# A change to a kernel

A Trainium2 kernel in raw Bass. Each change is traced through the code before it is run; then its result is given, and at the end why.

## The inputs

From the reference program:

~~~python
D_MODEL = 1024
BATCH = 1
SEQ = 256
DEPTH = 1
HEAD_DIM = 64
FOX_HEADS = 8
NSA_HEADS = 8
NSA_GROUPS = 2
NSA_HPG = NSA_HEADS // NSA_GROUPS
BRANCH_WIDTH = 512
N_BRANCH = 2
N_NSA_BRANCH = 3
ROPE_DIM = HEAD_DIM // 4
ROPE_THETA = 500000.0
Q_BLOCK = 128
CMP_LEN = 32
CMP_STRIDE = 16
CMP_HIDDEN = 2 * HEAD_DIM
SLC_LEN = 64
SLC_TOP = 16
WINDOW = 512
FORGET_BIAS_INIT = 4.0
FORCED_SCORE = 1e9
NEG_INF = -1e30
PEER_HEADS = 8
N_KEYS = 128
N_EXPERTS = N_KEYS * N_KEYS
PEER_QDIM = 256
PEER_TOPK = 16
PEER_CHUNK = 128
RMS_EPS = 1e-6
KV_WIDTH = NSA_GROUPS * HEAD_DIM
IN_SPLITS = (BRANCH_WIDTH, BRANCH_WIDTH, BRANCH_WIDTH, FOX_HEADS, BRANCH_WIDTH,
             KV_WIDTH, KV_WIDTH, KV_WIDTH, KV_WIDTH, KV_WIDTH, KV_WIDTH,
             NSA_HEADS * N_NSA_BRANCH, N_BRANCH * D_MODEL)
D_IN = sum(IN_SPLITS)
DELTA_HEAD_DIM = 128
DELTA_WIDTH = D_MODEL // 2
N_DELTA_HEADS = DELTA_WIDTH // DELTA_HEAD_DIM
SHORT_CONV = 5
CHUNK = 64
POOL_WINDOWS = (2, 4, 8, 16)
def setup_inputs(seed=0):
    out = dict(first_inputs(seed))
    for name, value in second_inputs(seed + 1).items():
        if name != "x":
            out[name + "_2"] = value
    return out
def setup_inputs(seed=0):
    import zlib
    import numpy as np
    out = dict(_drawn_inputs(seed))
    spreads = {}
    factors = {'norm_mix': 4.918,
     'fox_f_bias': 16.986,
     'nsa_cmp_pos': 7.747,
     'norm_ffn': 17.191,
     'norm_mix_w_2': 3.113,
     'head_norm_w_2': 5.809,
     'pool_scale_2': 4.03,
     'norm_ffn_w_2': 4.252,
     'norm_final_w_2': 8.081}
    for name, (base, spread) in spreads.items():
        noise = np.random.default_rng([zlib.crc32(name.encode()), seed]).standard_normal(out[name].shape)
        drawn = base * np.exp(spread * noise) if base else spread * noise
        out[name] = __import__('jax').numpy.asarray(drawn.astype(out[name].dtype))
    for name, factor in factors.items():
        out[name] = (out[name] * factor).astype(out[name].dtype)
    return out
~~~

## The kernel

This version passes the check below. Parts that the changes do not touch are left out, as marked.

~~~python
import concourse.bass as bass
from concourse import mybir
from contextlib import ExitStack
F32 = mybir.dt.float32
F32R = mybir.dt.float32r
U32 = mybir.dt.uint32
ALU = mybir.AluOpType
ACT = mybir.ActivationFunctionType
AX = mybir.AxisListType
P = 128
D = 1024
KB = D // P
# ... lines 13 to 15 left out
PW = 2048
BANK = 512
DH = 64
HEADS = 8
NCMP, CMP_LEN, CMP_STRIDE = 15, 32, 16
# ... lines 21 to 28 left out
    def __init__(self, eng, sem, n=0):
        self.eng, self.sem, self.n = eng, sem, n
# ... lines 31 to 36 left out
        self.tile, self.at = tile, 0
# ... lines 38 to 59 left out
def build_kernel(nc, A, out, debug=None):
    ctx = ExitStack()
    with ctx:
        def sb(stack, name, shape, dt=F32):
            return stack.enter_context(nc.sbuf_tensor(name, shape, dt))
        stage_sems = []
        def lasting_sem(name):
            return ctx.enter_context(nc.semaphore(name))
        def sem(name):
            stage_sems.append(nc.alloc_semaphore(name))
            return stage_sems[-1]
# ... lines 71 to 75 left out
        ident = sb(ctx, "ident", [P, P])
# ... lines 77 to 79 left out
        ps = ctx.enter_context(nc.psum_tensor("ps", [P, 8, BANK], F32))
# ... lines 81 to 92 left out
        def dump(stage, pairs):
            if debug is None or debug[0] != stage:
                return False
            with nc.Block() as block:
                @block.sync
                def _(sync):
                    for n, t in enumerate(pairs):
                        sync.dma_start(debug[1][n], t).then_inc(stored, 16)
                    sync.wait_ge(stored, 16 * len(pairs))
            return True
        class T:
            pass
        T.nc, T.A, T.ctx, T.sb, T.sem, T.link, T.ps = nc, A, ctx, sb, sem, link, ps
        T.chain_act, T.chain_dve = chain_act, chain_dve
        T.ident, T.h, T.gains, T.ss = ident, h, gains, ss
        T.dump, T.out, T.arena = dump, out, arena
        T.ring1, T.ring2_sems = ring1, ring2_sems
        def stream1(g):
            return A["stream1"][g]
        T.stream1 = stream1
# ... lines 113 to 117 left out
        T.stream2 = stream2
        x_loaded = sem("x_loaded")
        with nc.Block() as block:
# ... lines 121 to 127 left out
            def _(act):
                act.dma_start(gains[:, :, :], A["gains"]).then_inc(consts_loaded, 16)
                act.dma_start(ident[:, :], A["ident"]).then_inc(consts_loaded, 16)
# ... lines 131 to 136 left out
        T.hT_stack = ExitStack()
        T.hT = sb(T.hT_stack, "hT", [P, KB, S])
# ... lines 139 to 144 left out
        T.hT = sb(ctx, "hT2", [P, KB, S])
# ... lines 146 to 148 left out
    T.parts = r("h_parts", (2, KB, S))
    T.w_parts = r("w_parts", (2, 2, HW))
def front(T, name, gain, ring, g0, groups, small, refill, xs=None):
    nc, ps, hT, h, ss = T.nc, T.ps, T.hT, T.h, T.ss
    sem = T.sem
# ... lines 154 to 158 left out
    per = 2 if ring.slots == RING1 else 1
    n_split = sum(g[1] for g in groups if g[0] == "F")
    stack = ExitStack()
# ... lines 162 to 165 left out
        for mode, pieces, dst, func in groups:
# ... lines 167 to 179 left out
    with nc.Block() as block:
# ... lines 181 to 184 left out
        def _(act):
# ... lines 186 to 189 left out
            def split_high(u, i):
# ... lines 191 to 193 left out
                nc.scalar.activation(parts_of(u)[0], raw(u), ACT.Copy).then_inc(w_high, 1)
# ... lines 195 to 197 left out
            for b in range(TB):
# ... lines 199 to 203 left out
                if n_split:
                    act.wait_ge(bank_free, 2 * (b + 1))
                    nc.scalar.activation(T.parts[:, 0, 2 * b:2 * b + 2, :], hT[:, 2 * b:2 * b + 2, :], ACT.Copy).then_inc(h_high, 1)
# ... lines 207 to 218 left out
        def _(dve):
# ... lines 220 to 226 left out
            def split_low(u, i):
                dve.wait_ge(w_high, i * 8 + (u + 1))
                high, low = parts_of(u)
                nc.vector.tensor_tensor(low, raw(u), high.bitcast(F32), ALU.subtract).then_inc(w_low, 1)
            if n_split:
                split_low(0, 0)
                split_low(1, 0)
                for b in range(TB):
                    dve.wait_ge(h_high, b + 1)
                    two = slice(2 * b, 2 * b + 2)
                    nc.vector.tensor_tensor(T.parts[:, 1, two, :], hT[:, two, :], T.parts[:, 0, two, :].bitcast(F32),
                                            ALU.subtract).then_inc(h_low, 1)
# ... lines 239 to 244 left out
        def _(pe):
# ... lines 246 to 256 left out
            def body(group, p, n, i):
                mode, bank = group[0], n % 4
                pe.wait_ge(bank_free, i * 4 + (KB + n - 3))
                for half in range(2):
# ... lines 261 to 273 left out
                    if per == 2:
                        ring.arrived(pe, g, i * 2)
                        w = raw(2 * n + half)
                        for t in range(NT):
                            at = t * S + half * P
# ... lines 279 to 301 left out
def mixer1(T):
    nc, A, ps, sem = T.nc, T.A, T.ps, T.sem
    stack = ExitStack()
    sb = lambda name, shape: T.sb(stack, name, shape)
    h, hT, ident, ring = T.h, T.hT, T.ident, T.ring1
# ... lines 307 to 360 left out
    with nc.Block() as block:
# ... lines 362 to 366 left out
        def _(pe):
# ... lines 368 to 374 left out
            for j in range(2):
                for lh in range(4):
# ... lines 377 to 379 left out
                    for ll in range(8):
                        for grp in range(2):
                            lo, at = DH * grp, 64 * grp + 32 * (ll % 2)
# ... lines 383 to 388 left out
            for j in range(2):
                pe.wait_ge(hsum_ready, j + 1)
                for grp in range(2):
                    for par in range(2):
                        at = 64 * grp + 32 * par
# ... lines 394 to 408 left out
        def _(act):
# ... lines 410 to 415 left out
            for j in range(2):
                act.wait_ge(ring.used, G_CMP + 4 * (j + 1))
                nc.scalar.activation(hsum[:, j, :], ps[:, 2 + j, 0:P], ACT.Copy).then_inc(hsum_ready, 1)
            for j in range(2):
                act.wait_ge(hid_ps, j + 1)
                for grp in range(2):
                    nc.scalar.activation(hid[:, j, grp, 0:NCMP], ps[:, 4 + j, 16 * grp:16 * grp + NCMP], ACT.Gelu).then_inc(hid_ready, 1)
# ... lines 423 to 468 left out
FOX, CMP, SLC, WIN = range(4)
def attention(T, stack, proj, vtok, gates, clog, kcmp, vcmp, causal, mask_cmp, sel8):
    nc, A, ps, sem = T.nc, T.A, T.ps, T.sem
# ... lines 472 to 489 left out
    with nc.Block() as block:
        @block.tensor
        def _(pe):
            def score(n):
# ... lines 494 to 497 left out
                rows = slice(t * P, (t + 1) * P)
# ... lines 499 to 511 left out
            def transposes(n):
# ... lines 513 to 517 left out
                for q in range(4):
                    for b in range(blocks):
                        cols = slice(0, NCMP) if kind == CMP else slice(b * P, (b + 1) * P)
                        rows = NCMP if kind == CMP else P
                        at = ps[0:rows, 4 + q // 2, (q % 2) * S + b * P:(q % 2) * S + (b + 1) * P]
                        last = nc.tensor.transpose(at, lg[:, n % LB, q, cols], T.ident[:, :])
                last.then_inc(pt_ps, 1)
            def values(n):
# ... lines 526 to 532 left out
                for q, (par, hp) in enumerate(slots):
                    hl = 2 * hp + par
                    dst = ps[DH * par:DH * (par + 1), 6 + hp, 0:P]
                    for b in range(blocks):
# ... lines 537 to 539 left out
                        rows = NCMP if kind == CMP else P
# ... lines 541 to 545 left out
        def _(dve):
            link = T.link(dve, "dve", T.chain_dve)
            def mask_max(n):
# ... lines 549 to 558 left out
                nc.vector.tensor_tensor(quad(x), sc(n)[:, :, :, 0:w],
                                        m.unsqueeze(1).unsqueeze(1).broadcast_to([P, 2, 2, w]), ALU.add).then_inc(masked, 1)
# ... lines 561 to 563 left out
            def normalise(n):
# ... lines 565 to 576 left out
                nc.vector.tensor_tensor(x, x, stat[:, n % LB, 3, :].unsqueeze(2).broadcast_to([P, 4, w]), ALU.mult).then_inc(p_ready, 1)
            stages(mask_max, normalise)
        @block.scalar
        def _(act):
# ... lines 581 to 588 left out
            def evacuate(n):
# ... lines 590 to 593 left out
                rows, blocks = (NCMP, 1) if kind == CMP else (P, t + 1)
                src = ps[0:rows, 4:6, :].rearrange("p c (q b s) -> p (c q) b s", q=2, b=2)[:, :, 0:blocks, :]
                nc.scalar.activation(pT[0:rows, n % 2, :, 0:blocks, :], src, ACT.Copy).then_inc(pt_sb, 1)
            def output(n):
                t, hg, kind = units[n]
                if kind in (FOX, WIN):
                    act.wait_ge(values_done, n + 1)
                    nc.scalar.activation(yT[:, kind == WIN, 2 * hg:2 * hg + 2, t * P:(t + 1) * P],
                                         ps[:, 6:8, 0:P], ACT.Copy).then_inc(out_sb, 1)
# ... lines 603 to 609 left out
    h, ident = T.h, T.ident
    with nc.Block() as block:
# ... lines 612 to 616 left out
        def _(pe):
# ... lines 618 to 630 left out
            for c in range(8):
# ... lines 632 to 634 left out
                for t in range(NT):
                    at = t * S + (c % 2) * P
# ... lines 637 to 673 left out
def peer(T):
    nc, A, ps, sem, ring = T.nc, T.A, T.ps, T.sem, T.ring1
    h, hT, ident = T.h, T.hT, T.ident
# ... lines 677 to 680 left out
    stack = ExitStack()
# ... lines 682 to 713 left out
    with nc.Block() as block:
# ... lines 715 to 738 left out
        def _(pool):
            def body(r, i, u):
                pool.wait_ge(early_high, u + 1)
                nc.gpsimd.tensor_tensor(early_part(r, 1), raw_early(r), early_part(r, 0).bitcast(F32),
                                        ALU.subtract).then_inc(early_low, 1)
# ... lines 744 to 768 left out
        def _(act):
            for b in range(8):
                t, n0 = b // 4, 4 * (b % 4)
                act.wait_ge(sc_ps, b + 1)
                nc.scalar.activation(sc[:, t, n0:n0 + 4, :], ps[:, b, :].rearrange("p (n k) -> p n k", n=4),
                                     ACT.Copy).then_inc(sc_sb, 1)
            def high(r, i):
                ring.arrived(act, G_EARLY + r, i * (E // 4))
                nc.scalar.activation(early_part(r, 0), raw_early(r), ACT.Copy).then_inc(early_high, 1)
# ... lines 778 to 793 left out
            for t in range(NT):
                act.wait_ge(key_ps, t + 1)
                nc.scalar.activation(keyT[:, :, t * P:(t + 1) * P], ps[:, t, 0:3 * P].rearrange("p (c s) -> p c s", c=3),
                                     ACT.Copy).then_inc(key_sb, 1)
        @block.vector
        def _(dve):
            link = T.link(dve, "dve", T.chain_dve)
            dve.wait_ge(iota_loaded, 16)
            for t in range(NT):
# ... lines 803 to 806 left out
                halves = v16[:, t, :, :].rearrange("p (h c) k -> p h c k", c=2)
                full = [P, HEADS, TOPK, TOPK]
                link(nc.vector.tensor_tensor(cand[:, :, :, :], halves[:, :, 0, :].unsqueeze(3).broadcast_to(full),
                                             halves[:, :, 1, :].unsqueeze(2).broadcast_to(full), ALU.add))
# ... lines 811 to 818 left out
                for c in range(2):
                    link(nc.vector.tensor_tensor(eq[:, :, :], abf[:, c, :].unsqueeze(2).broadcast_to([P, HK, TOPK]),
                                                 iota16[:, :].unsqueeze(1).broadcast_to([P, HK, TOPK]), ALU.is_equal))
                    by_head = eq[:, :, :].rearrange("p (h k) j -> p h k j", h=HEADS)
                    link(nc.vector.tensor_tensor(by_head, by_head, idx[:, :, c, :].unsqueeze(2).broadcast_to(full), ALU.mult))
# ... lines 824 to 826 left out
                nc.vector.tensor_tensor(w, top[:, t, :, :], top[:, t, :, 0:1].broadcast_to([P, HEADS, TOPK]),
                                        ALU.subtract).then_inc(w_sub, 1)
            for t in range(NT):
# ... lines 830 to 833 left out
                nc.vector.tensor_tensor(w, w, sm[:, t, :].unsqueeze(2).broadcast_to([P, HEADS, TOPK]),
                                        ALU.mult).then_inc(key_ready, 1)
    stack.close()
    if T.dump("keys", [keyT[:, :, :], hT[:, :, :]]):
# ... lines 838 to 845 left out
    with nc.Block() as block:
# ... lines 847 to 893 left out
        def _(act):
# ... lines 895 to 902 left out
            def out(n, r, i, first):
                act.wait_ge(wt_ps, i * 2 + (r + 1))
                w = ps[:, r, :].rearrange("p (s a) -> p s a", s=4)
                nc.scalar.activation(wt[:, 0:NFULL, bass.ds(n * 4, 4)].rearrange("p a s -> p s a"), w[:, :, 0:NFULL],
                                     ACT.Copy).then_inc(wt_sb, 1)
                if not first:
                    act.wait_ge(wl_used, i * 2 + (r - 1))
                nc.scalar.activation(wl[:, r, :, :], w[:, :, NFULL:], ACT.Copy).then_inc(wl_sb, 1)
# ... lines 911 to 929 left out
    if T.dump("wt", [wt]):
# ... lines 931 to 934 left out
    stack = ExitStack()
# ... lines 936 to 961 left out
    with nc.Block() as block:
# ... lines 963 to 978 left out
        def _(act):
            def u_high(r, turn):
                ring.arrived(act, G_PEER + 2 * (r % 2), turn)
                nc.scalar.activation(uh[:, r % 2, :], raw_u(r), ACT.Copy).then_inc(uh_ready, 1)
            def v_high(r, turn):
                ring.arrived(act, G_PEER + 2 * (r % 2) + 1, turn)
                nc.scalar.activation(vh[:, r % 2, :], raw_v(r), ACT.Copy).then_inc(vh_ready, 1)
            def activate(r, n):
# ... lines 987 to 989 left out
                nc.scalar.activation(ch[:, r % 2, :], coef[:, r % 2, :], ACT.Copy).then_inc(ch_ready, 1)
# ... lines 991 to 1005 left out
            def late_high(r, i, n):
                act.wait_ge(o_done, n - 1)
                ring.arrived(act, G_LATE + r, i)
                nc.scalar.activation(vh[:, r % 2, :], raw_late(r), ACT.Copy).then_inc(vh_ready, 1)
                nc.scalar.activation(ch[:, r % 2, :], late_coef(n), ACT.Copy).then_inc(ch_ready, 1)
            late(act, late_high)
        @block.vector
        def _(dve):
            def u_low(r, n):
                dve.wait_ge(uh_ready, n + 1)
                nc.vector.tensor_tensor(ul[:, r % 2, :], raw_u(r), uh[:, r % 2, :].bitcast(F32), ALU.subtract).then_inc(ul_ready, 1)
            def v_low(r, n):
                dve.wait_ge(vh_ready, n + 1)
                nc.vector.tensor_tensor(vl[:, r % 2, :], raw_v(r), vh[:, r % 2, :].bitcast(F32), ALU.subtract).then_inc(vl_ready, 1)
            def weigh(r, n):
# ... lines 1021 to 1024 left out
                nc.vector.tensor_tensor(cl[:, r % 2, :], c, ch[:, r % 2, :].bitcast(F32), ALU.subtract).then_inc(cl_ready, 1)
# ... lines 1026 to 1037 left out
            def late_low(r, i, n):
                dve.wait_ge(vh_ready, n + 1)
                nc.vector.tensor_tensor(vl[:, r % 2, :], raw_late(r), vh[:, r % 2, :].bitcast(F32), ALU.subtract).then_inc(vl_ready, 1)
                dve.wait_ge(ch_ready, n + 1)
                nc.vector.tensor_tensor(cl[:, r % 2, :], late_coef(n), ch[:, r % 2, :].bitcast(F32), ALU.subtract).then_inc(cl_ready, 1)
# ... lines 1043 to 1073 left out
    return T.dump("h2", [h[:, :, :]])
def norm_tokens(T, name, sync_extra=None, add_banks=False, store=None):
    nc, A, ps, sem, h, ss = T.nc, T.A, T.ps, T.sem, T.h, T.ss
    stack = ExitStack()
# ... lines 1078 to 1118 left out
DHEADS, DK, CH = 4, 128, 64
NU = NT * 2 * DHEADS
G2_OUT, G2_EXP = 10, 14
LEVELS = 6
def second_block(T):
    nc, A, ps, sem = T.nc, T.A, T.ps, T.sem
    h, hT, ident = T.h, T.hT, T.ident
# ... lines 1126 to 1131 left out
    if T.dump("x2", [h[:, :, :]]):
        return True
    stack = ExitStack()
    sb = lambda name, *shape: T.sb(stack, name, [P, *shape])
    high_c = Carve(high)
    utok = high_c(2, NT, 256)
    pool_m = high_c(NT, 4, S)
    qkv = high_c(12, S)
    more = Carve(high[:, 8192:])
    vT = more(DHEADS, S)
# ... lines 1142 to 1144 left out
    z = more(DHEADS, S)
    oT = more(KB, S)
    masks = sb("masks", 2, LEVELS + 1, P)
# ... lines 1148 to 1156 left out
    tok2 = sb("tok2", 2, NT, DHEADS, P)
    loads = [(pool_m, "pool_m"), (masks[:, :, :, :], "masks"), (same_chunk[:, :], "same_chunk"), (ones[:, :], "ones"),
# ... lines 1159 to 1176 left out
    front(T, "mix2", 2, ring, 0, [("F", 6, qkv.rearrange("p (n c) s -> p n (c s)", c=2), ACT.Copy),
                                  ("F", 2, z[:, :, :].rearrange("p (n c) s -> p n (c s)", c=2), ACT.Silu),
                                  ("T", 2, utok.rearrange("p n t c -> p n (t c)"), ACT.Copy)], small, refill, xs=xs)
    split_stack.close()
    T.low = T.sb(stack, "low", [P, 4 * PW])
# ... lines 1182 to 1184 left out
    taps = low_c(DHEADS, 5, P)
# ... lines 1186 to 1188 left out
    qkT = qk_high(2, DHEADS, S)
    part = lambda i: (qkT[:, i, :, :], qkT[:, i, :, :], vT[:, :, :])[i] if i < 2 else vT[:, :, :]
    abr = sb("abr", 6, NT, 2, DHEADS)
# ... lines 1192 to 1195 left out
    pool_ps, pool_sb, pool2_ps, g_in, g_exp, al_exp, a_in = (sem(f"pl_{n}") for n in ("ps", "sb", "ps2", "g_in", "g_exp", "al_exp", "a_in"))
    with nc.Block() as block:
        @block.scalar
        def _(act):
            link = T.link(act, "act", T.chain_act)
            for b in range(8):
                nc.scalar.activation(part(b // 4)[:, b % 4, :], qkv[:, b, :], ACT.Copy, scale=conv_w[:, b, 2:3]).then_inc(centre, 1)
            for b in range(DHEADS):
                for tap in range(5):
                    last = nc.scalar.activation(taps[:, b, tap, :], ident[:, :], ACT.Copy, scale=conv_w[:, 8 + b, tap:tap + 1])
                last.then_inc(taps_ready, 1)
            ab = ps[:, 4, 0:32].rearrange("p (t d c h) -> p t d c h", t=NT, d=2, c=2)
            nc.scalar.activation(abr[:, 0, :, :, :], ab[:, :, :, 0, :], ACT.Copy).then_inc(a_in, 1)
# ... lines 1209 to 1223 left out
            for n, b in enumerate((2, 3, 0, 1)):
                act.wait_ge(kv_ps, n + 1)
                nc.scalar.activation(tok2[:, b // 2, b % 2, :, :], ps[:, 4 + b, :].rearrange("p (h d) -> p h d", h=DHEADS),
                                     ACT.Copy).then_inc(kv_sb, 1)
            act.wait_ge(pool_ps, 4)
            nc.scalar.activation(dp[:, :, :].rearrange("p g s -> p (g s)"), ps[:, 0:2, :].rearrange("p b c -> p (b c)"),
                                 ACT.Copy).then_inc(pool_sb, 1)
            act.wait_ge(pool2_ps, 1)
            for i in range(4):
                nc.scalar.activation(oT[:, 4 + i, :], ps[:, 2 + i // 2, (i % 2) * S:(i % 2 + 1) * S], ACT.Copy, scale=pool_scale[:, i:i + 1])
        @block.vector
        def _(dve):
# ... lines 1236 to 1250 left out
            dtb = dt_bias[:, :].rearrange("p (d h) -> p d h", d=2).unsqueeze(1).broadcast_to([P, NT, 2, DHEADS])
# ... lines 1252 to 1262 left out
            for i in range(2):
                nc.vector.tensor_tensor(diag[:, 8 * i:8 * i + 8, :], ident[:, :].unsqueeze(1).broadcast_to([P, 8, P]),
                                        rs[:, 8 * i:8 * i + 8].unsqueeze(2).broadcast_to([P, 8, P]), ALU.mult).then_inc(diag_ready, 1)
# ... lines 1266 to 1269 left out
            alb = a_log[:, :].rearrange("p (d h) -> p d h", d=2).unsqueeze(1).broadcast_to([P, NT, 2, DHEADS])
# ... lines 1271 to 1276 left out
        def _(pe):
            for b in range(DHEADS):
                pe.wait_ge(taps_ready, b + 1)
                for n, tap in enumerate((2, 0, 1, 3, 4)):
                    off = tap - 2
                    lo, hi = max(0, -off), min(S, S - off)
                    at = (b % 2) * S
                    last = nc.tensor.matmul(ps[:, 5 + b // 2, at + lo:at + hi], taps[:, b, tap, :], qkv[:, 8 + b, lo + off:hi + off],
# ... lines 1285 to 1300 left out
            for b in (2, 3, 0, 1):
# ... lines 1302 to 1304 left out
                for hd in range(DHEADS):
                    last = nc.tensor.transpose(ps[:, 4 + b, hd * P:(hd + 1) * P], src[:, hd, (b % 2) * P:(b % 2 + 1) * P], ident[:, :])
# ... lines 1307 to 1315 left out
            last.then_inc(pool2_ps, 1)
    if T.dump("conv", [qkT[:, :, :, :], vT[:, :, :], oT[:, 4:8, :], abr[:, 4:6, :, :, :]]):
        stack.close()
        return True
    return delta(T, stack, z, oT, masks, same_chunk, ones, head_norm, tok2, qkT, beta, g_)
def delta(T, stack, z, oT, masks, same_chunk, ones, head_norm, tok2, qkT, beta, g_):
    nc, A, ps, sem = T.nc, T.A, T.ps, T.sem
    h, ident, ring = T.h, T.ident, T.ring2
    low_c = Carve(T.low[:, :])
# ... lines 1325 to 1331 stand in the diff
    grp = lambda x, b: x[:, 4 * b:4 * b + 4, :]
    bank4 = lambda b: ps[:, b, :].rearrange("p (h c) -> p h c", h=DHEADS)
    inc = lambda d: masks[:, d, LEVELS, :]
    names = ("bc_ready", "cum_ps", "scal_sb", "scal_exp", "row_ps", "eg_ready", "d2_in", "d2_ready", "brow_used", "kq_ps", "at_ready",
             "egl_ready", "mats_ready")
    bc_ready, cum_ps, scal_sb, scal_exp, row_ps, eg_ready, d2_in, d2_ready, brow_used, kq_ps, at_ready, egl_ready, mats_ready = (
        sem(f"dl_{n}") for n in names)
    all_units = lambda x: x.rearrange("p t d h -> p (t d h)")
    with nc.Block() as block:
        @block.vector
        def _(dve):
            link = T.link(dve, "dve", T.chain_dve)
            nc.vector.tensor_copy(gbc, all_units(g_).unsqueeze(2).broadcast_to([P, NU, P])).then_inc(bc_ready, 1)
            nc.vector.tensor_copy(bbc, all_units(beta).unsqueeze(2).broadcast_to([P, NU, P])).then_inc(bc_ready, 1)
            dve.wait_ge(cum_ps, 1)
            link(nc.vector.tensor_copy(scal[:, 0:2, :].rearrange("p a u -> p (a u)"), ps[:, 0, 0:2 * NU]))
            nc.vector.tensor_tensor(scal[:, 2, :], scal[:, 1, :], scal[:, 0, :], ALU.subtract).then_inc(scal_sb, 1)
            for b in range(4):
                dve.wait_ge(row_ps, b + 1)
                dve.wait_ge(eg_ready, b + 1)
                for u in range(4 * b, 4 * b + 4):
                    last = nc.vector.tensor_scalar(qkm[:, u, :], ps[:, b, (u % 4) * P:(u % 4 + 1) * P], scal[:, 0, u:u + 1], 0.0,
                                                   ALU.subtract, ALU.min)
                last.then_inc(d2_in, 1)
            for b in range(4):
                dve.wait_ge(d2_ready, b + 1)
                dve.wait_ge(row_ps, 4 + b + 1)
                nc.vector.tensor_tensor(grp(at, b), grp(qkm, b), bank4(4 + b), ALU.mult).then_inc(brow_used, 1)
            dve.wait_ge(brow_used, 4)
            for b in range(4):
                dve.wait_ge(kq_ps, 2 * (b // 2) + 1)
                nc.vector.tensor_tensor(grp(at, b), grp(at, b), bank4(b // 2), ALU.mult).then_inc(at_ready, 1)
                dve.wait_ge(kq_ps, 2 * (b // 2) + 2)
                link(nc.vector.tensor_tensor(grp(qkm, b), grp(qkm, b), bank4(2 + b // 2), ALU.mult))
                nc.vector.tensor_tensor(grp(qkm, b), grp(qkm, b), inc(b % 2).unsqueeze(1).broadcast_to([P, 4, P]), ALU.mult)
            dve.wait_ge(scal_exp, 2)
            link(nc.vector.tensor_tensor(scal[:, 3, :], scal[:, 4, :], all_units(beta), ALU.mult))
            for b in range(4):
                t = b // 2
                bc = lambda r: scal[:, r, 4 * b:4 * b + 4].unsqueeze(2).broadcast_to([P, 4, P])
                nc.vector.tensor_tensor(grp(kb_, b), tok2[:, 0, t, :, :], bc(3), ALU.mult)
                nc.vector.tensor_tensor(grp(vb, b), tok2[:, 1, t, :, :],
                                        all_units(beta)[:, 4 * b:4 * b + 4].unsqueeze(2).broadcast_to([P, 4, P]), ALU.mult).then_inc(mats_ready, 1)
        @block.gpsimd
        def _(pool):
            pool.wait_ge(eg_ready, 4)
            for d in range(2):
                for t in range(NT):
                    u = (2 * t + d) * 4
                    col = 63 if d == 0 else 0
                    ends = eg[:, u:u + 4, :].rearrange("p h (c s) -> p c h s", c=2)[:, :, :, col]
                    last = nc.gpsimd.tensor_copy(egl[:, t, d, :, :], ends)
            last.then_inc(egl_ready, 1)
            for b in range(4):
                nc.gpsimd.tensor_tensor(grp(qdec, b), qkT[:, 0, :, (b // 2) * P:(b // 2 + 1) * P], grp(eg, b), ALU.mult)
            pool.wait_ge(scal_exp, 2)
            for b in range(4):
                nc.gpsimd.tensor_tensor(grp(kdec, b), tok2[:, 0, b // 2, :, :],
                                        scal[:, 2, 4 * b:4 * b + 4].unsqueeze(2).broadcast_to([P, 4, P]), ALU.mult)
        @block.scalar
        def _(act):
            for b in range(4):
                act.wait_ge(row_ps, b + 1)
                nc.scalar.activation(grp(eg, b), bank4(b), ACT.Exp).then_inc(eg_ready, 1)
# ... lines 1396 to 1398 left out
            for b in range(4):
                act.wait_ge(d2_in, b + 1)
                nc.scalar.activation(grp(qkm, b), grp(qkm, b), ACT.Exp).then_inc(d2_ready, 1)
        @block.tensor
        def _(pe):
# ... lines 1404 to 1407 left out
            nc.tensor.matmul(ps[:, 0, NU:2 * NU], same_chunk[:, :], all_units(g_), start=True, stop=True).then_inc(cum_ps, 1)
# ... lines 1409 to 1414 left out
            for b in range(4):
                for u in range(4 * b, 4 * b + 4):
                    last = nc.tensor.matmul(ps[:, 4 + b, (u % 4) * P:(u % 4 + 1) * P], bbc[:, u, :], ident[:, :], start=True, stop=True)
                last.then_inc(row_ps, 1)
            pe.wait_ge(d2_in, 4)
            for t in range(NT):
                for c in range(2):
                    for hd in range(DHEADS):
                        cols = slice(t * P, (t + 1) * P)
                        last = nc.tensor.matmul(ps[:, 2 * c + t, hd * P:(hd + 1) * P], qkT[:, 1, hd, cols], qkT[:, 1 - c, hd, cols],
                                                start=True, stop=True)
                    last.then_inc(kq_ps, 1)
# ... lines 1427 to 1437 stand in the diff
        def _(pool):
            for n in range(STEPS):
                lev, b = n // 4, n % 4
# ... lines 1441 to 1464 stand in the diff
                if lev == 0:
# ... lines 1466 to 1476 stand in the diff
                if n + 1 < STEPS:
                    inner(n + 1)
                outer(n)
        @block.scalar
        def _(act):
            for n in range(4, STEPS):
# ... lines 1483 to 1508 stand in the diff
    wu_ps, w_sb, u_sb, v_ps, v_sb, s_ps, s_sb, o_ps, o_sb, o_sum, on_sq, on_ps, on_ms, on_rt, on_r, o_ready = (sem(f"scan_{n}") for n in (
        "wu_ps", "w_sb", "u_sb", "v_ps", "v_sb", "s_ps", "s_sb", "o_ps", "o_sb", "o_sum", "on_sq", "on_ps", "on_ms", "on_rt", "on_r", "o_ready"))
    on_diag, on_bc = sem("scan_on_diag"), sem("scan_on_bc")
    orn = T.sb(stack, "orn", [P, 8])
    odiag = kb_[:, 0:8, :]
    steps = [(st, d) for st in range(4) for d in range(2)]
    def place(st, d):
        c = st if d == 0 else 3 - st
        t, lo = c // 2, CH * (c % 2)
        return c, (2 * t + d) * 4, slice(lo, lo + CH), t, c % 2
    with nc.Block() as block:
        @block.tensor
        def _(pe):
# ... lines 1522 to 1532 stand in the diff
                    pe.wait_ge(u_sb, b)
            pe.wait_ge(w_sb, 4)
            for st in range(4):
                both = [(2 * st + d, d, *place(st, d)) for d in range(2)]
                for n, d, c, u0, cols, t, half in both:
                    if st:
                        pe.wait_ge(s_sb, n - 1)
                        for q in range(4):
                            last = nc.tensor.matmul(ps[cols, 2 + d, q * P:(q + 1) * P], wT[:, u0 + q, cols], state[:, d, q, :], start=True, stop=True)
# ... lines 1542 to 1548 left out
                for n, d, c, u0, cols, t, half in both:
                    if st:
                        pe.wait_ge(o_sb, n - 1)
                    for q in range(4):
                        dst = ps[:, 4 + d, q * CH:(q + 1) * CH]
# ... lines 1554 to 1558 left out
            for hd in range(DHEADS):
                for t in range(NT):
                    last = nc.tensor.matmul(ps[:, 0, hd * NT + t:hd * NT + t + 1], od[:, 1, hd, t * P:(t + 1) * P], ones[:, 0:1],
                                            start=True, stop=True)
            last.then_inc(on_ps, 1)
            for b in range(2):
                pe.wait_ge(on_diag, b + 1)
                nc.tensor.matmul(ps[:, 2 + b, :], ones[:, :], odiag[:, 4 * b:4 * b + 4, :].rearrange("p a c -> p (a c)"),
                                 start=True, stop=True).then_inc(on_bc, 1)
        @block.vector
        def _(dve):
            link = T.link(dve, "dve", T.chain_dve)
            for b in range(4):
                dve.wait_ge(wu_ps, 2 * b + 2)
                nc.vector.tensor_copy(grp(u_, b), bank4(2 * (b % 2) + 1)).then_inc(u_sb, 1)
            dve.wait_ge(u_sb, 4)
            for st in range(4):
                both = [(2 * st + d, d, *place(st, d)) for d in range(2)]
                for n, d, c, u0, cols, t, half in both:
                    if st:
                        dve.wait_ge(v_ps, n - 1)
                        dve.wait_ge(o_ps, n - 1)
                        nc.vector.tensor_tensor(vnew[cols, d, :, :], u_[cols, u0:u0 + 4, :], bank4(2 + d)[cols], ALU.subtract).then_inc(v_sb, 1)
                    else:
                        nc.vector.tensor_copy(vnew[cols, d, :, :], u_[cols, u0:u0 + 4, :]).then_inc(v_sb, 1)
                for n, d, c, u0, cols, t, half in both:
                    if st == 3:
                        continue
                    dve.wait_ge(s_ps, n + 1)
                    if st == 0:
                        nc.vector.tensor_copy(state[:, d, :, :], bank4(6 + d)).then_inc(s_sb, 1)
                    else:
                        dve.wait_ge(s_sb, n - 1)
                        dve.wait_ge(o_ps, n + 1)
                        for q in range(4):
                            last = nc.vector.scalar_tensor_tensor(state[:, d, q, :], state[:, d, q, :], egl[:, t, d, half, q:q + 1],
                                                                  bank4(6 + d)[:, q, :], ALU.mult, ALU.add)
# ... lines 1596 to 1604 left out
            link(nc.vector.reciprocal(orn[:, :], orn[:, :]))
            for b in range(2):
                nc.vector.tensor_tensor(odiag[:, 4 * b:4 * b + 4, :], ident[:, :].unsqueeze(1).broadcast_to([P, 4, P]),
                                        orn[:, 4 * b:4 * b + 4].unsqueeze(2).broadcast_to([P, 4, P]), ALU.mult).then_inc(on_diag, 1)
            for b in range(2):
                dve.wait_ge(on_bc, b + 1)
                nc.vector.tensor_tensor(oT[:, 2 * b:2 * b + 2, :], o[:, 2 * b:2 * b + 2, :], ps[:, 2 + b, :].rearrange("p (a s) -> p a s", a=2),
                                        ALU.mult).then_inc(o_ready, 1)
        @block.scalar
        def _(act):
            for b in range(4):
                act.wait_ge(wu_ps, 2 * b + 1)
                nc.scalar.activation(grp(wT, b), bank4(2 * (b % 2)), ACT.Copy).then_inc(w_sb, 1)
            for n, (st, d) in enumerate(steps):
                c, u0, cols, t, half = place(st, d)
                act.wait_ge(o_ps, n + 1)
                nc.scalar.activation(od[:, d, :, c * CH:(c + 1) * CH], ps[:, 4 + d, 0:S].rearrange("p (h s) -> p h s", h=4),
                                     ACT.Copy).then_inc(o_sb, 1)
            act.wait_ge(on_ms, 1)
            nc.scalar.activation(orn[:, :], orn[:, :], ACT.Sqrt).then_inc(on_rt, 1)
    res2 = sem("res2")
    with nc.Block() as block:
        @block.sync
        def _(sync):
            for g in range(G2_OUT + RING2, G2_EXP + RING2):
# ... lines 1630 to 1647 left out
    if T.dump("x3", [h[:, :, :]]):
        return True
    return experts(T)
def experts(T):
    nc, A, ps, sem = T.nc, T.A, T.ps, T.sem
    h, hT, ident, ring = T.h, T.hT, T.ident, T.ring2
    expert_stack = ExitStack()
    low_c, high_c = Carve(T.sb(expert_stack, "low2", [P, 4 * PW])), Carve(T.arena[:, RING2 * PW:])
    xs = low_c(NT, D)
    xg = low_c(KB, NEXP * CAP)
    onehot = high_c(NT, NEXP * CAP)
    yb = high_c(D)
    sg, hh, hidT = high_c(BANK), high_c(BANK), high_c(4, P)
    stack = ExitStack()
    sb = lambda name, *shape: T.sb(stack, name, [P, *shape])
# ... lines 1663 to 1687 left out
    with nc.Block() as block:
        @block.vector
        def _(dve):
# ... lines 1691 to 1694 left out
            nc.vector.tensor_tensor(probs[:, :, :], lgt, st[:, 0, :].unsqueeze(2).broadcast_to([P, NT, NEXP]), ALU.subtract).then_inc(ex_sub, 1)
# ... lines 1696 to 1698 left out
            nc.vector.tensor_tensor(probs[:, :, :], probs[:, :, :], st[:, 2, :].unsqueeze(2).broadcast_to([P, NT, NEXP]), ALU.mult).then_inc(ex_p, 1)
# ... lines 1700 to 1702 left out
            for r in range(CAP // 8):
                eight = slice(8 * r, 8 * r + 8)
# ... lines 1705 to 1710 left out
            nc.vector.tensor_copy(rep[:, 0, :, :], place_f[:, :].unsqueeze(1).broadcast_to([NEXP, 4, CAP]))
            nc.vector.tensor_copy(rep[:, 1, :, :], gate[:, :].unsqueeze(1).broadcast_to([NEXP, 4, CAP]))
            nc.vector.tensor_tensor(diag[:, :, :], place_f[:, :].unsqueeze(1).broadcast_to([NEXP, NEXP, CAP]),
                                    ident[0:NEXP, 0:NEXP].unsqueeze(2).broadcast_to([NEXP, NEXP, CAP]), ALU.mult).then_inc(rep_ready, 1)
# ... lines 1715 to 1722 left out
        def _(act):
            act.wait_ge(ex_sub, 1)
            nc.scalar.activation(probs[:, :, :], probs[:, :, :], ACT.Exp).then_inc(ex_exp, 1)
            for k in range(KB):
                act.wait_ge(xg_ps, k + 1)
                nc.scalar.activation(xg[:, k, :], ps[:, k % 4, :], ACT.Copy, scale=T.gains[:, 3, k:k + 1]).then_inc(xg_sb, 1)
        @block.tensor
        def _(pe):
            pe.wait_ge(ex_p, 1)
            for t in range(NT):
                last = nc.tensor.transpose(ps[0:NEXP, 5, t * P:(t + 1) * P], probs[:, t, :], ident[:, :])
            last.then_inc(pt_ps, 1)
            pe.wait_ge(rep_ready, 1)
            for a in range(2):
                last = nc.tensor.transpose(ps[:, 6, a * NEXP:(a + 1) * NEXP], rep[:, a, :, :].rearrange("p c s -> p (c s)"), ident[0:NEXP, 0:NEXP])
# ... lines 1738 to 1746 left out
    if T.dump("xg", [xg, cols[:, :, :]]):
# ... lines 1748 to 1751 left out
    with nc.Block() as block:
# ... lines 1753 to 1763 left out
        def _(pe):
# ... lines 1765 to 1767 left out
            with pe.Fori(0, NEXP) as e:
                turn = e * (PER // RING2)
                pe.wait_ge(xe_ready, e + 1)
                for r in range(2 * KB):
                    ring.arrived(pe, G2_EXP + r, turn)
                    w, k = ring.piece(G2_EXP + r), r % KB
                    for j in range(4):
                        last = nc.tensor.matmul(ps[32 * j:32 * (j + 1), 4 + r // KB, :], xe[:, k, :], w[:, j * BANK:(j + 1) * BANK],
                                                start=(k == 0), stop=(k == KB - 1), tile_position=(0, 32 * j))
                    last.then_inc(ring.used, 1)
                pe.wait_ge(hh_ready, e + 1)
                for i in range(4):
                    last = nc.tensor.transpose(ps[:, 4, i * P:(i + 1) * P], hh[:, i * P:(i + 1) * P], ident[:, :])
                last.then_inc(t_ps, 1)
                pe.wait_ge(hid_ready, e + 1)
                for r in range(KB):
# ... lines 1784 to 1786 left out
                    for j in range(4):
                        last = nc.tensor.matmul(ps[32 * j:32 * (j + 1), 6 + half, :], hidT[:, i, 32 * j:32 * (j + 1)], w[:, j, :],
                                                start=(i == 0), stop=(i == 3), tile_position=(0, 32 * j))
# ... lines 1790 to 1799 left out
        def _(act):
            with act.Fori(0, NEXP) as e:
# ... lines 1802 to 1804 left out
                nc.scalar.activation(hidT.rearrange("p i c -> p (i c)"), ps[:, 4, :], ACT.Copy).then_inc(hid_ready, 1)
                act.wait_ge(ring.used, used(PER, e))
                nc.scalar.activation(yb, ps[:, 6:8, :].rearrange("p b c -> p (b c)"), ACT.Copy).then_inc(y_ready, 1)
# ... lines 1808 to 1824 left out
def host_arrays(inputs):
# ... lines 1826 to 1838 left out
    out["ident"] = np.eye(P, dtype=f32)
# ... lines 1840 to 1842 left out
    parts, at = {}, 0
    for name, n in sizes.items():
        parts[name] = w[:, at:at + n]
        at += n
# ... lines 1847 to 1892 left out
    chunk = i[:, None] // CH == i[None, :] // CH
    masks = np.zeros((P, 2, LEVELS + 1, P), f32)
    for lev in range(LEVELS):
        b = 1 << lev
        pair = i[:, None] // (2 * b) == i[None, :] // (2 * b)
        m = pair & ((i[:, None] // b) % 2 == 0) & ((i[None, :] // b) % 2 == 1)
        masks[:, 0, lev], masks[:, 1, lev] = m, m.T
    masks[:, 0, LEVELS] = chunk & (i[:, None] <= i[None, :])
    masks[:, 1, LEVELS] = chunk & (i[:, None] >= i[None, :])
    out["masks"] = masks
# ... lines 1903 to 1911 left out
    def tables(positions):
        inv = np.power(f32(500000.0), -np.arange(0, 16, 2, dtype=f32) / f32(16))
        ang = positions.astype(f32)[:, None] * inv[None, :]
# ... lines 1915 to 1919 left out
        return np.stack([cos, sin], axis=1)
# ... lines 1921 to 1951 left out
~~~

## The check

Each version is built for the chip and then run in the instruction-level simulator with its race detector on. The run must end, and the outputs must be finite and agree with the reference within bounds. A version can fail by a data race, a semaphore race, a deadlock, NaN or inf, wrong values, a read of memory that it has not written, or a refusal by the build. The simulator fills memory that was never written with NaN and refuses most reads of bytes that still belong to an earlier tile.

## Change 1, to the kernel above

~~~diff
--- before.py
+++ after.py
@@ -1325,7 +1325,7 @@
     high_c = Carve(T.arena[:, RING2 * PW:])
     kb_, vb, kdec, qdec = (low_c(NU, P) for _ in range(4))
     at, qkm, eg = (high_c(NU, P) for _ in range(3))
-    x_, xT = eg, high_c(NU, P)
+    u_ = high_c(NU, P)
     gbc, bbc = kb_, vb
     scal = T.sb(stack, "scal", [P, 6, NU])
     egl = T.sb(stack, "egl", [P, NT, 2, 2, DHEADS])
@@ -1427,11 +1427,16 @@
     if T.dump("mats", [at, qkm]):
         stack.close()
         return True
-    low_tri = tok2[:, 0, :, :, :].rearrange("p t h d -> p (t h) d")
-    low_p = tok2[:, 1, :, :, :].rearrange("p t h d -> p (t h) d")
-    alt = lambda n: low_tri[:, 4 * (n % 2):4 * (n % 2) + 4, :]
-    pb = lambda n: low_p[:, 4 * (n % 2):4 * (n % 2) + 4, :]
-    alt_ready, p_ps, p_sb, xx_ps, x_done = (sem(f"inv_{n}") for n in ("alt", "p_ps", "p_sb", "xx_ps", "x_done"))
+    xx = eg.rearrange("p u (a c) -> p u a c", a=2)
+    spare = tok2[:, 0, :, :, :].rearrange("p t h d -> p (t h d)")
+    half4 = lambda at: spare[:, at:at + 256].rearrange("p (h c) -> p h c", h=DHEADS)
+    alt = lambda n: half4(256 * (n % 2))
+    pb = lambda n: half4(512 + 256 * (n % 2))
+    eye = T.sb(stack, "eye", [P, CH])
+    halves = [slice(CH * c, CH * (c + 1)) for c in range(2)]
+    bank_p = lambda n: ps[:, n % 2, 0:256].rearrange("p (h c) -> p h c", h=DHEADS)
+    bank_xx = lambda n: ps[:, 2 + n % 2, :].rearrange("p (h a c) -> p h a c", h=DHEADS, a=2)
+    alt_ready, p_ps, p_sb, xx_ps, x_done, eye_ready = (sem(f"inv_{n}") for n in ("alt", "p_ps", "p_sb", "xx_ps", "x_done", "eye"))
     STEPS = 4 * LEVELS
     with nc.Block() as block:
         @block.gpsimd
@@ -1441,24 +1446,30 @@
                 if n >= 2:
                     pool.wait_ge(p_ps, n - 1)
                 if 2 <= n < 6:
-                    pool.wait_ge(x_done, 2 * (n - 1))
-                nc.gpsimd.tensor_tensor(alt(n), grp(at, b), masks[:, b % 2, lev, :].unsqueeze(1).broadcast_to([P, 4, P]),
-                                        ALU.mult).then_inc(alt_ready, 1)
+                    pool.wait_ge(x_done, n - 1)
+                for rows in halves:
+                    last = nc.gpsimd.tensor_tensor(alt(n)[rows], grp(at, b)[rows, :, rows],
+                                                   masks[rows, b % 2, lev, rows].unsqueeze(1).broadcast_to([CH, 4, CH]), ALU.mult)
+                last.then_inc(alt_ready, 1)
         @block.tensor
         def _(pe):
             def inner(n):
                 lev, b = n // 4, n % 4
                 pe.wait_ge(alt_ready, n + 1)
+                if n == 0:
+                    pe.wait_ge(eye_ready, 1)
                 if n >= 2:
                     if n - 2 < 4:
-                        pe.wait_ge(x_done, 2 * (n - 1))
+                        pe.wait_ge(x_done, n - 1)
                     else:
                         pe.wait_ge(p_sb, n - 5)
                 if lev:
-                    pe.wait_ge(x_done, 2 * (n - 3))
+                    pe.wait_ge(x_done, n - 3)
                 for q in range(4):
-                    rhs = grp(x_, b)[:, q, :] if lev else ident[:, :]
-                    last = nc.tensor.matmul(ps[:, n % 2, q * P:(q + 1) * P], alt(n)[:, q, :], rhs, start=True, stop=True)
+                    for rows in halves:
+                        rhs = grp(xx, b)[rows, q, 0, :] if lev else eye[rows, :]
+                        last = nc.tensor.matmul(bank_p(n)[rows, q, :], alt(n)[rows, q, :], rhs, start=True, stop=True,
+                                                tile_position=(rows.start, rows.start))
                 last.then_inc(p_ps, 1)
             def outer(n):
                 lev, b = n // 4, n % 4
@@ -1466,11 +1477,14 @@
                     return
                 pe.wait_ge(p_sb, n - 3)
                 if n - 2 >= 4:
-                    pe.wait_ge(x_done, 2 * (n - 1))
+                    pe.wait_ge(x_done, n - 1)
                 for q in range(4):
-                    last = nc.tensor.matmul(ps[:, 2 + 2 * (n % 2), q * P:(q + 1) * P], grp(xT, b)[:, q, :], pb(n)[:, q, :], start=True, stop=True)
-                for q in range(4):
-                    last = nc.tensor.matmul(ps[:, 3 + 2 * (n % 2), q * P:(q + 1) * P], pb(n)[:, q, :], grp(xT, b)[:, q, :], start=True, stop=True)
+                    for a in range(2):
+                        for rows in halves:
+                            xt, p_ = grp(xx, b)[rows, q, 1, :], pb(n)[rows, q, :]
+                            lhsT, rhs = (xt, p_) if a == 0 else (p_, xt)
+                            last = nc.tensor.matmul(bank_xx(n)[rows, q, a, :], lhsT, rhs, start=True, stop=True,
+                                                    tile_position=(rows.start, rows.start))
                 last.then_inc(xx_ps, 1)
             inner(0)
             for n in range(STEPS):
@@ -1483,26 +1497,29 @@
                 act.wait_ge(p_ps, n + 1)
                 if n >= 6:
                     act.wait_ge(xx_ps, n - 5)
-                nc.scalar.activation(pb(n), bank4(n % 2), ACT.Copy).then_inc(p_sb, 1)
+                nc.scalar.activation(pb(n), bank_p(n), ACT.Copy).then_inc(p_sb, 1)
         @block.vector
         def _(dve):
-            eye = ident[:, :].unsqueeze(1).broadcast_to([P, 4, P])
+            for rows in halves:
+                last = nc.vector.tensor_copy(eye[rows, :], ident[rows, rows])
+            last.then_inc(eye_ready, 1)
+            dve.wait_ge(eye_ready, 1)
             for n in range(STEPS):
                 lev, b = n // 4, n % 4
                 if lev == 0:
+                    eyes = eye[:, :].unsqueeze(1).broadcast_to([P, 4, CH])
                     dve.wait_ge(p_ps, n + 1)
-                    nc.vector.tensor_tensor(grp(x_, b), eye, bank4(n % 2), ALU.subtract).then_inc(x_done, 1)
+                    nc.vector.tensor_tensor(grp(xx, b)[:, :, 0, :], eyes, bank_p(n), ALU.subtract)
                     dve.wait_ge(alt_ready, n + 1)
-                    nc.vector.tensor_tensor(grp(xT, b), eye, alt(n), ALU.subtract).then_inc(x_done, 1)
+                    nc.vector.tensor_tensor(grp(xx, b)[:, :, 1, :], eyes, alt(n), ALU.subtract).then_inc(x_done, 1)
                 else:
                     dve.wait_ge(xx_ps, n - 3)
-                    dve.wait_ge(x_done, 2 * (n - 3))
-                    nc.vector.tensor_tensor(grp(x_, b), grp(x_, b), bank4(2 + 2 * (n % 2)), ALU.subtract).then_inc(x_done, 1)
-                    nc.vector.tensor_tensor(grp(xT, b), grp(xT, b), bank4(3 + 2 * (n % 2)), ALU.subtract).then_inc(x_done, 1)
-    if T.dump("inv", [xT]):
+                    dve.wait_ge(x_done, n - 3)
+                    nc.vector.tensor_tensor(grp(xx, b), grp(xx, b), bank_xx(n), ALU.subtract).then_inc(x_done, 1)
+    if T.dump("inv", [eg]):
         stack.close()
         return True
-    wT, u_ = at, x_
+    wT = at
     vnew = tok2[:, 0, :, :, :]
     state = tok2[:, 1, :, :, :]
     od = Carve(T.arena[:, RING2 * PW + 8192:])(2, DHEADS, S)
@@ -1522,11 +1539,15 @@
             for b in range(4):
                 for q in range(4):
                     u = 4 * b + q
-                    last = nc.tensor.matmul(ps[:, 2 * (b % 2), q * P:(q + 1) * P], kb_[:, u, :], xT[:, u, :], start=True, stop=True)
+                    for rows in halves:
+                        last = nc.tensor.matmul(ps[:, 2 * (b % 2), q * P + rows.start:q * P + rows.stop], kb_[rows, u, :],
+                                                xx[rows, u, 1, :], start=True, stop=True)
                 last.then_inc(wu_ps, 1)
                 for q in range(4):
                     u = 4 * b + q
-                    last = nc.tensor.matmul(ps[:, 2 * (b % 2) + 1, q * P:(q + 1) * P], xT[:, u, :], vb[:, u, :], start=True, stop=True)
+                    for rows in halves:
+                        last = nc.tensor.matmul(ps[rows, 2 * (b % 2) + 1, q * P:(q + 1) * P], xx[rows, u, 1, :], vb[rows, u, :],
+                                                start=True, stop=True, tile_position=(rows.start, rows.start))
                 last.then_inc(wu_ps, 1)
                 if b >= 1:
                     pe.wait_ge(w_sb, b)
~~~

### Trace

1. The hunks in order.
- Hunk 1: the third carve of `high_c` becomes `u_`; `x_` and `xT` go.
- Hunk 2: `xx` views `eg` as [P, 16, 2, 64]; `alt`, `pb` become [P, 4, 64] pieces of `tok2[:, 0]`; new SBUF `eye` [P, 64]; `bank_p` is columns 0:256 of bank n % 2; `bank_xx` is bank 2 + n % 2; new semaphore `eye_ready`.
- Hunk 3: Pool writes `alt` in two halves; `x_done` waits halve; `inner` issues 64-row matmuls at `tile_position` (0,0) and (64,64).
- Hunk 4: `outer` writes both products into one bank, with the same tiles.
- Hunk 5: ScalarE reads `bank_p`; VectorE builds `eye`; one `x_done` increment a step; `u_` no longer aliases `x_`.
- Hunk 6: the `wT` and `u` matmuls split by `rows`.

2. Space and layout. `alt` covers columns 0:256 and 256:512 of `spare`, `pb` 512:768 and 768:1024; `tok2[:, 0]` holds 2·4·128 = 1024 columns, so the four pieces are disjoint and fit. `eye` adds 256 bytes a partition. `u_` is written by `tensor_copy(grp(u_, b), ...)` before `dve.wait_ge(u_sb, 4)` and its reads. `xx` overwrites `eg`, whose readers sit in the previous block.

3. Does `x_done` still count? It stands at n + 1 after step n. Pool at n = 2 waits 1 (step 0 read `alt(0)`), at n = 5 waits 4 (step 3 read `alt(3)`), and `p_ps >= n - 1` covers the PE read. `inner(2)` waits 1 before reusing bank 0; `inner(6)` waits `p_sb >= 1`, the copy of step 4; `inner(4)` waits `x_done >= 1` for group 0; `inner(23)` waits 20, step 19, group 3. `outer(6)` waits 5, the read of bank 2 in step 4; `outer(23)` waits 22, step 21, bank 3. `outer(4)` reads group 0 behind `inner(4)`. At level 0 the increment sits on the second VectorE instruction only, on an in-order queue. The counts agree and no wait points forward: `inner(n+1)` needs step n − 3, and VectorE step n needs `xx_ps >= n - 3`, which is `outer(n)`.

4. Is `eye` written before it is read? Rows 0:64 and 64:128 are copied from `ident[rows, rows]`; `eye_ready` follows the second copy; `inner(0)` waits for it and VectorE waits on its own semaphore. The two copies and the two Pool writes touch disjoint partitions. The Pool and VectorE SBUF inputs start on the same partition as each other (0 or 64). Closed by `pe.wait_ge(eye_ready, 1)`.

5. Values. The masks at lev 0..5 pair blocks up to 2·32 = 64 wide, so the matrices are block diagonal in 64 and dropping the off-diagonal blocks loses only zeros. `inner`: out [64, 64] = altᵀ·X. `outer` a = 0 gives X·P into slot 0, a = 1 gives Pᵀ·Xᵀ into slot 1, matching `xx`'s layout. Hunk 6: `kb_[rows, u, :]` [64,128] against `xx[rows, u, 1, :]` [64,64] gives [128, 64] at the columns of that chunk; the `u` product gives [64, 128] on `rows`. Every matmul has `start=True, stop=True`, so nothing accumulates and every column read is written. The arithmetic matches the old version.

6. Do the tiled matmuls of `inner` and `outer` collide? At n = 0, q = 0 one matmul from row tile 0 writes bank 0, partitions 0–63, and the next from row tile 64 writes bank 0, partitions 64–127, with no wait between. The Trainium skill, "PSUM — Partial Sum Buffer", states that the measured collision between row tiles is on one bank and one 32-partition quadrant, and that different quadrants of a bank ran clean for two engines; it also quotes AWS that different row tiles cannot access one bank at the same time. Here the quadrants are 0–1 against 2–3. By the quadrant rule this is clean; by the quoted bank rule it is a conflict already. The same holds for `bank_xx` and the `u` matmuls. The tile positions match the operands' start partitions. This stays a possible fault.

7. The `wT` matmuls of hunk 6. At b = 0, q = 0: the first reads `kb_[0:64, 0, :]` and writes `ps[:, 0, 0:64]`; the second reads `kb_[64:128, 0, :]` and writes `ps[:, 0, 64:128]`. The Trainium skill, "TensorE: Matmul & The Clock Gate", states that the row tile follows the start partition of the operands, that matmuls on different row groups run concurrently, starting a few nanoseconds apart, and that they complete in program order. These two are therefore row tiles 0 and 64. Both outputs span all 128 partitions of bank 0, so all four quadrants are shared. Is there a wait between them? The loop `for rows in halves:` holds only the matmul; `last.then_inc(wu_ps, 1)` comes after all eight, and the only PE waits are `w_sb` and `u_sb` at the end of the trip. Completion order does not keep the writes apart in time. Disjoint columns do not help: the PSUM page guards by bank and quadrant, not by address, and reports the error for two row tiles of one tiling mode. Both are 64×128 tiles. The pattern repeats for q = 1..3, and at b = 1, 3 in bank 2. This is a bank conflict under either reading of step 6.

8. Is that matmul legal without `tile_position`? The position would be (0,0) and (64,0). The printed lines do not show what the builder does when it is omitted and `lhsT` and `rhs` start at partition 64, so no refusal is concluded from it. The printed lines of `attention` and `mixer1` slice operands at partition 64, but their matmul lines are left out.

9. Bank reuse in the scan block is unchanged: trip b = 2 rewrites banks 0 and 1 after the waits at the end of trip 1 for `w_sb >= 1` and `u_sb >= 1`. ScalarE reads bank 0 while PE writes bank 1, and VectorE reads bank 1; the banks differ. In the inverse block ScalarE reads bank n % 2 only from n = 4, after `inner(4)` waited `p_sb >= -1`; the read of bank 0 by VectorE at step 2 needs `x_done >= 3`, but `inner(4)` has n − 2 = 2 < 4 and takes the `x_done >= 3` branch, which corrects the first reading and closes it.

10. Weighing. Counts, first writes and values hold. Two places put different row tiles into one bank with no wait: the diagonal tiles from `inner(0)` onward, a conflict only under the whole-bank rule, and the `wT` pairs, which share bank and quadrants on every schedule. Both fall in the same class. The forecast is a PSUM bank conflict reported as a data race, at the latest at the first `wT` pair in bank 0.

Verdict before the run: it fails with a data race (chance of passing: 27 in 100).

### Result

The version failed with a data race.

~~~text
PsumBankConflict: PSUM bank conflict (core 0): PE WRITE(ps) and the earlier PE WRITE(ps) both use PSUM bank 0, partitions 0-31, and nothing orders them: the earlier instruction is PE instruction #7945 and engine PE is only synchronized with PE instructions through #7944. PSUM collision: two Tensor Engine matmuls from different row tiles (stationary operands at SBUF partitions 0 and 64, tiling mode 64x128) write the same PSUM bank quadrant (partitions 0-127 and 0-127) without ordering. The PE array runs different row tiles of one tiling mode concurrently; on trn2 this is NRT error 1004 (PSUM_COLLISION) at 4 or more fp32 columns per matmul and silently wrong sums at 1-2 columns.
Prior Instruction I-7937 :  PE Matmult out=[dt.float32@ps_set:[[4096, 128], [1, 64]]] in=[dt.float32@arena_set+20544:[[32768, 64], [1, 64]], dt.float32@low_set:[[8192, 64], [1, 128]]] start_tensor_calc=True stop_tensor_calc=True tile_size=(64, 128) tile_position=(0, 0) 
Current Instruction I-7938 :  PE Matmult out=[dt.float32@ps_set+64:[[4096, 128], [1, 64]]] in=[dt.float32@arena_set+2117696:[[32768, 64], [1, 64]], dt.float32@low_set+524288:[[8192, 64], [1, 128]]] start_tensor_calc=True stop_tensor_calc=True tile_size=(64, 128) tile_position=(64, 0) 
~~~

## Trying a fix

Step 7 found this: I-7937 and I-7938 are the `wT` pair, tile positions (0, 0) and (64, 0), outputs 64 columns apart in bank 0 across partitions 0-127. A repair must separate the row tiles; banks 4-7 are idle here, so each half gets its own.

~~~diff
--- before.py
+++ after.py
@@ -1541,5 +1541,5 @@
                     u = 4 * b + q
                     for rows in halves:
-                        last = nc.tensor.matmul(ps[:, 2 * (b % 2), q * P + rows.start:q * P + rows.stop], kb_[rows, u, :],
+                        last = nc.tensor.matmul(ps[:, 4 + 2 * (b % 2) + rows.start // CH, q * CH:(q + 1) * CH], kb_[rows, u, :],
                                                 xx[rows, u, 1, :], start=True, stop=True)
                 last.then_inc(wu_ps, 1)
@@ -1636,5 +1636,6 @@
             for b in range(4):
                 act.wait_ge(wu_ps, 2 * b + 1)
-                nc.scalar.activation(grp(wT, b), bank4(2 * (b % 2)), ACT.Copy).then_inc(w_sb, 1)
+                w_src = ps[:, 4 + 2 * (b % 2):6 + 2 * (b % 2), 0:4 * CH].rearrange("p c (h s) -> p h c s", h=DHEADS)
+                nc.scalar.activation(grp(wT, b).rearrange("p h (c s) -> p h c s", c=2), w_src, ACT.Copy).then_inc(w_sb, 1)
             for n, (st, d) in enumerate(steps):
                 c, u0, cols, t, half = place(st, d)
~~~

Row tile 0 now writes only banks 4 and 6, row tile 64 only 5 and 7, and each trip reuses its pair behind the unchanged `w_sb` wait. `w_sb >= 4` precedes the scan's own use of banks 4-7. ScalarE reassembles the same columns through a four-dimensional view, as `evacuate` already does. The remaining risks are the `u` tiles, which share bank 1 or 3 but not a quadrant, and a later fault in left-out scan lines; both look small. Chance of passing: 88 in 100.

The patched version passed the check.

The run confirms that the patch cures the fault: the two halves of `wT` now lie in different banks, with no wait added, no overlap given up and the split kept. The patched version was not run on a chip. "Row tile 0 now writes only banks 4 and 6" and "row tile 64 only 5 and 7" hold for the `wT` products alone: the `u` products of both row tiles write banks 1 and 3.

## Why change 1 failed

The deciding rule is in the message and in the Trainium skill, "PSUM — Partial Sum Buffer": different row tiles of one tiling mode must not write one bank and quadrant unordered, even at disjoint columns. Before the change one 128-row matmul wrote each block, so no second row tile existed. On a chip the failing version would go wrong too, with error 1004 at this width.

The diagonal tiles, sharing a bank across quadrants, remain. The checker allows them; that page's AWS quote forbids them per bank.

The trace in hindsight. Step 7 decided it. Step 1 miscounts: `at, qkm, eg` take the first three carves of `high_c`, so `u_` is the fourth; nothing rests on it. Step 3's "`inner(n+1)` needs step n − 3" is incomplete: for `inner(2)` to `inner(5)` the wait `x_done >= n - 1`, with n the argument of `inner`, asks for the step two before it, which still points backward. Step 9 is false in "after `inner(4)` waited `p_sb >= -1`": n − 2 = 2 < 4 selects `x_done >= 3`, as the step itself then states.

The first result settles step 8, which rested on the builder: the omitted `tile_position` became (0, 0) and (64, 0). That step's last sentence is too wide: the printed lines of `mixer1` compute such offsets but slice no operand with them; nothing rests on it. The runs settle step 6 for the checker only: the diagonal tiles of `inner` and `outer` ran without a report and stand, with those of `u`, in the patched version. Step 2's size of `tok2` rests on `NT` = 2, whose definition is left out.

To carry over. When matmuls of one tiling mode read operands from different row tiles, as at partitions 0 and 64 after a 128-row matmul is split along the contraction, list the bank and output partitions of each. If they share a bank and a quadrant with no wait between them, disjoint columns do not protect them.
